# A change to a kernel

A Trainium2 kernel in Tile. Each change is traced through the code before it is run; then its result is given, and at the end why.

## The inputs

From the reference program:

~~~python
D_MODEL = 1024
BATCH = 1
SEQ = 1024
DEPTH = 1
CTX_LEN = 256
GRID_W = 64
CONV_K = 4
NORM_EPS = 1e-6
LRU_W = 1024
LRU_BLOCKS = 8
LRU_BW = LRU_W // LRU_BLOCKS
LRU_C = 8.0
GDN_HEADS = 8
GDN_DK = 128
GDN_DV = 128
GDN_CHUNK = 64
GDN_QKV = 2 * GDN_HEADS * GDN_DK + GDN_HEADS * GDN_DV
GDN_SCALE = GDN_DK ** -0.5
SSD_INNER = 1024
SSD_HEADDIM = 64
SSD_HEADS = SSD_INNER // SSD_HEADDIM
SSD_GROUPS = 2
SSD_STATE = 128
SSD_CHUNK = 128
SSD_XBC = SSD_INNER + 2 * SSD_GROUPS * SSD_STATE
N_BRANCH = 3
BRANCH_W = 1024
N_GROUPS = 4
EXPERTS_PER_GROUP = 8
N_EXPERTS = N_GROUPS * EXPERTS_PER_GROUP
TOP_K = 2
EXPERT_FF = 512
MOE_BLOCK = 128
IN_SIZES = (LRU_W, LRU_W, GDN_QKV, GDN_HEADS * GDN_DV, 2 * GDN_HEADS, 2 * GDN_HEADS,
            SSD_INNER, SSD_XBC, 2 * SSD_HEADS, N_BRANCH * D_MODEL)
IN_WIDTH = sum(IN_SIZES)
kernel_name = "hybrid_lru_gdn_ssd_hmoe_dit"
~~~

The reference program's inputs, by name, type and shape:

~~~text
x: float32 [1, 1024, 1024]
c: float32 [1, 1024]
ctx: float32 [1, 256, 1024]
c_ctx: float32 [1024]
w_mod: float32 [1, 1024, 6144]
b_mod: float32 [1, 6144]
norm1_w: float32 [1, 1024]
norm2_w: float32 [1, 1024]
w_in: float32 [1, 1024, 11840]
lru_conv_w: float32 [1, 4, 1024]
lru_conv_b: float32 [1, 1024]
lru_wa: float32 [1, 2, 8, 128, 128]
lru_ba: float32 [1, 2, 1024]
lru_wi: float32 [1, 2, 8, 128, 128]
lru_bi: float32 [1, 2, 1024]
lru_lambda: float32 [1, 2, 1024]
gdn_conv_w: float32 [1, 4, 3072]
gdn_a_log: float32 [1, 2, 8]
gdn_dt_bias: float32 [1, 2, 8]
gdn_norm_w: float32 [1, 128]
ssd_conv_w: float32 [1, 4, 1536]
ssd_conv_b: float32 [1, 1536]
ssd_a_log: float32 [1, 2, 16]
ssd_dt_bias: float32 [1, 2, 16]
ssd_d: float32 [1, 2, 16]
ssd_norm_w: float32 [1, 1024]
w_branch: float32 [1, 3, 1024, 1024]
w_out: float32 [1, 1024, 1024]
router_group_w: float32 [1, 1024, 4]
router_group_b: float32 [1, 4]
router_expert_w: float32 [1, 1024, 32]
router_expert_b: float32 [1, 32]
expert_w1: float32 [1, 32, 1024, 512]
expert_w3: float32 [1, 32, 1024, 512]
expert_w2: float32 [1, 32, 512, 1024]
final_norm_w: float32 [1024]
~~~

## The kernel

This version passes the check below. Parts that the changes do not touch are left out, as marked.

~~~python
from collections import deque
from contextlib import ExitStack
import numpy as np
import concourse.bacc as bacc
import concourse.bass as bass
import concourse.tile as tile
from concourse import mybir
from concourse.bass_utils import run_bass_kernel_spmd
F32 = mybir.dt.float32
F32R = mybir.dt.float32r
I32 = mybir.dt.int32
U32 = mybir.dt.uint32
# ... lines 13 to 16 left out
DRAM = bass.MemoryType.DRAM
P = 128
D = 1024
KT = D // P
# ... lines 21 to 31 left out
RAWS = 7
WB = 3
# ... lines 34 to 115 left out
CFIRST = True
CM = None
# ... lines 118 to 127 left out
        self.used = {}
# ... lines 129 to 198 left out
    def tile(self, shape, dt, tag=None, name=None, bufs=None):
        kw = {k: v for k, v in (("tag", tag), ("bufs", bufs)) if v}
        t = self.p.tile(shape, dt, name=name, **kw)
        q = self.old.setdefault(tag or name, deque())
        n = bufs or self.kw.get("bufs", 1)
        self.clk.avail[t.tensor.name] = self.clk.used.get(q.popleft(), 0.0) if tag and len(q) == n else self.floor
        q.append(t.tensor.name)
        self.names.append(t.tensor.name)
        return t
# ... lines 208 to 223 left out
class Core:
# ... lines 225 to 232 left out
        self.flags = set()
        self.live = [0, 0]
        self.gates = 0
    def pool(self, name, bufs=1, **kw):
        return self.ctx.enter_context(self.clk.pool(self.tc, name=name, bufs=bufs, **kw))
    def consts(self):
# ... lines 239 to 241 left out
        self.ident = cp.tile([P, P], F32, name="ident")
# ... lines 243 to 279 left out
    def mmblock(self, ps, hi, lo, rhs, n, mid=None, kouter=False, gate=None):
# ... lines 281 to 295 left out
    def run(self, jobs):
        for j in jobs:
# ... lines 298 to 301 left out
            hi, lo = self.ws.get()
# ... lines 303 to 328 left out
    def tick(self, idle=False):
# ... lines 330 to 343 left out
        if idle and not moved and self.post:
            later = [r + m for _, r, m in self.post if r + m > clk.now]
            assert later, "side tasks wait for each other"
            clk.t["tensor"] = min(later) + 1e-6
    def add(self, gen, first=False, margin=None):
        self.post.insert(0 if first else len(self.post), [gen, 0.0, MARGIN if margin is None else margin])
    def wait(self, *flags):
        while not all(f in self.flags for f in flags):
            yield True
    def take(self, pool, tag, n=1):
        while pool.used[tag] + n > pool.bufs[tag]:
            yield True
        pool.used[tag] += n
    def until(self, *flags):
        while not all(f in self.flags for f in flags):
# ... lines 359 to 394 left out
                    ps = self.aux.tile([P, 512], F32, tag="aux", name="pmr")
# ... lines 396 to 405 left out
    def start(self, xp):
# ... lines 407 to 432 left out
        for T in (4, 6):
# ... lines 434 to 452 left out
            ps = self.aux.tile([P, 512], F32, tag="aux", name="pst")[:, :len(xs) * P]
# ... lines 454 to 459 left out
        pt = pm[0]
# ... lines 461 to 470 left out
        def put(ps, h, k, c0, n, col, i):
            tmp = xp.tile([P, 512], F32, tag="tmp", name="tmp", bufs=3)[:, :n]
            hi, lo = [a[:, k, c0:c0 + n] for a in h]
            sc = dict(func=AF.Identity, scale=s1[:, k, col:col + 1], bias=m0[:, k, col:col + 1])
# ... lines 475 to 531 left out
        for _ in self.softplus(self.sp4, nl, lc, [P, 16], "lsp"):
# ... lines 533 to 535 left out
    def lru_conv(self, b, ps, wts):
# ... lines 537 to 541 left out
        yield from self.wait(("lx", b))
# ... lines 543 to 547 left out
        yield from self.wait(("ls", b, 0), ("ls", b, 1))
# ... lines 549 to 553 left out
        yield from self.wait(("ly", b))
# ... lines 555 to 558 left out
    def lru_scan(self, b, d, u, wts, hs):
# ... lines 560 to 568 left out
                pg = self.aux.tile([P, 512], F32, tag="aux", name="psg")
# ... lines 570 to 573 left out
        if b:
            yield from self.wait(("lt", b - 1, d))
        if d:
            yield from self.wait(("lg", b, 0))
# ... lines 578 to 596 left out
        yield from self.wait(("la", b, 1 - d))
# ... lines 598 to 651 left out
    def smalls(self, ps, n, t0, lat):
# ... lines 653 to 662 left out
        for i, v in enumerate(views):
            pa = self.aux.tile([P, 512], F32, tag="aux", name="pa")
# ... lines 665 to 679 left out
        if lat:
            yield from self.wait(("sm", False))
        ts = slice(t0, t0 + nt)
        nc.scalar.activation(out=t["beta"][:, ts, :], in_=raw[:, 0:nt, 0:16], func=AF.Sigmoid)
        for pre, c0, w, r0 in (("g", 16, 16, 0), ("s", 32, 32, 16)):
# ... lines 685 to 694 left out
            nc.vector.tensor_tensor(out=t[pre + "lo"][:, ts, :], in0=gn, in1=hi.bitcast(F32), op=ALU.subtract)
# ... lines 696 to 699 left out
                pc = self.aux.tile([P, 512], F32, tag="aux", name="pc")
# ... lines 701 to 705 left out
            pt = self.aux.tile([P, 512], F32, tag="aux", name="pt")
# ... lines 707 to 736 left out
    def ssd_block(self, b, ps, n, lat, dst, flag):
# ... lines 738 to 741 left out
        chan, tok, col = dst
# ... lines 743 to 757 left out
        if tok is not None:
            for t0 in range(0, n // P, 4):
                m = min(4, n // P - t0)
                yield from self.room()
                pt = self.aux.tile([P, 512], F32, tag="aux", name="ptr")
# ... lines 763 to 779 left out
        ps = self.aux.tile([P, 512], F32, tag="aux", name="pss")
        nc.tensor.matmul(ps, lhsT=bt, rhs=xd.rearrange("p a b -> p (a b)"), start=True, stop=True)
# ... lines 782 to 785 left out
    def ssd_ctx_jobs(self, g):
        ids = [BB + g] + [XB + 4 * g + i for i in range(4)]
        st = {}
        def states():
            yield from self.wait(("sm", False), *[("sc", b) for b in ids])
# ... lines 791 to 799 left out
        def done(b, ps, lat):
            if not st:
                if g:
                    self.until(("sst", 0))
                st["xs"] = self.sc.tile([P, 2, 512], F32, tag="xs", name="xsc")
                st["bt"] = self.sc.tile([P, 2, P], F32, tag="bt", name="btc")
# ... lines 806 to 817 left out
    def ssd_intra(self, g, T, s, t0):
# ... lines 819 to 823 left out
        pc = self.aux.tile([P, 512], F32, tag="aux", name="pcb")
# ... lines 825 to 832 left out
        for q in range(2):
            h0 = 8 * g + 4 * q
            gm = sp.tile([P, 4, 4, P], F32R, tag=f"gm{s}", name="gm")
# ... lines 836 to 844 left out
            pa = self.aux.tile([P, 512], F32, tag="aux", name="parg")
# ... lines 846 to 849 left out
            for h in range(4):
                nc.scalar.activation(out=t1[:, h, :], in_=cb[:, 0, :], func=AF.Copy,
                                     scale=t["ssp"][:, T + 2, h0 + h:h0 + h + 1])
# ... lines 853 to 863 left out
        py = self.aux.tile([P, 512], F32, tag="aux", name="py")
# ... lines 865 to 869 left out
    def ssd_scan(self, g, d, t0):
# ... lines 871 to 873 left out
        st = self.sst[g][d]
        sv = st.rearrange("p (a b) -> p a b", b=64)
        xs, ya = t0["xs"], t0["ya"]
        for k in range(8):
# ... lines 878 to 883 left out
            yield from self.wait(("si", g, T))
            ps = self.aux.tile([P, 512], F32, tag="aux", name="pcs")
# ... lines 886 to 894 left out
                ps = self.aux.tile([P, 512], F32, tag="aux", name="pss")
                nc.tensor.matmul(ps, lhsT=t0["bt"][:, T, :], rhs=xd.rearrange("p a b -> p (a b)"), start=True,
                                 stop=True)
# ... lines 898 to 901 left out
    def ssd_group(self, g, t0):
# ... lines 903 to 909 left out
        yield from self.wait(("ss", g, 0), ("ss", g, 1))
        self.flags.add(("sg", g))
    def ssd_gate(self, b, ps, ya):
# ... lines 913 to 920 left out
        for t0 in (0, 4):
            pt = self.aux.tile([P, 512], F32, tag="aux", name="ptz")
# ... lines 923 to 929 left out
    def ssd_final(self, g, ya):
        nc = self.nc
        sp = self.sp
        yield from self.wait(*[("sz", SZ + 4 * g + c) for c in range(4)])
        ss = sp.tile([P, 8], F32, tag="ss", name="ss")
        for T in range(8):
# ... lines 936 to 941 left out
        for T in range(8):
# ... lines 943 to 946 left out
        for c in range(4):
            yield from self.take(sp, "cv")
            o = sp.tile([P, SEQ], F32, tag="cv", name="o")
            ov = o.rearrange("p (r w) -> p w r", w=GW)
            for t0 in (0, 4):
                pt = self.aux.tile([P, 512], F32, tag="aux", name="pto")
                for i in range(4):
                    nc.tensor.transpose(pt[:, i * P:(i + 1) * P], ya[:, t0 + i, c * P:(c + 1) * P], self.ident)
                nc.scalar.activation(out=ov[:, 8 * t0:8 * t0 + 32, :], in_=pt.rearrange("p (w r) -> p w r", r=ROWS),
                                     func=AF.Copy, scale=self.pp["snw"][:, 4 * g + c:4 * g + c + 1])
                yield
            nc.sync.dma_start(out=self.br[2][4 * g + c], in_=o)
            sp.used["cv"] -= 1
        self.flags.add(("sf", g))
    def ssd_jobs(self, g, n):
# ... lines 962 to 974 left out
        def group():
            yield from self.wait(("sm", True), ("sst", g), *[("sl", b) for b in ids])
            if g:
                yield from self.wait(("sf", g - 1))
            t["ya"] = self.sp.tile([P, 8, 512], F32, tag="ya", name="ya")
            yield from self.ssd_group(g, t)
        def zs(b, ps, lat):
            self.add(self.ssd_gate(b, ps, t["ya"]))
        return [begin] + [(b, "lat", done) for b in ids] + [lambda: self.add(group())] + self.gate_jobs(n) + \
# ... lines 984 to 994 stand in the diff
            b |= dict.fromkeys([n for n in parts if n[0] == "u" or n[2] == "1"], 1)
            b |= {f"{n}{d}": 1 for d in range(2) for n in ("k2", "w", "S")}
        return BufPool(self.clk, tc, "gdn", b)
    def gdn_fixed(self, lat):
        nc = self.nc
        self.Yf = self.gx.tile([P, 2, 8, P], F32, name="Yf")
        nc.vector.memset(self.Yf, 0.0)
        self.tri = self.gx.tile([P, 2, 32], F32, name="tri")
        for q in range(4):
# ... lines 1004 to 1011 stand in the diff
        if n == CTX:
            yield
        self.nc.scalar.activation(out=out, in_=out, func=AF.Silu)
        yield
        self.flags.add(flag)
    def gdn_keys(self, bt, norms=True, keys=True):
        nc = self.nc
        g = self.gd
        yield from self.room()
        pk = self.aux.tile([P, 512], F32, tag="aux", name="pk")
        for e in range(4):
            nc.tensor.transpose(pk[:, e * P:(e + 1) * P], bt.kT(e), self.ident)
        if keys:
            bt.kt = g.tile([P, 4, P], F32, tag="kt", name="kt")
            nc.scalar.activation(out=bt.kt.rearrange("p t c -> p (t c)"), in_=pk, func=AF.Copy)
        if norms:
            jk = g.tile([P, 4, P], F32, tag="jk", name="jk")
            nc.scalar.activation(out=jk.rearrange("p t c -> p (t c)"), in_=pk, func=AF.Square)
            sk = g.tile([P, 4], F32, tag="sm", name="sk")
            nc.vector.tensor_reduce(out=sk, in_=jk, axis=AX.X, op=ALU.add)
            nc.vector.tensor_scalar(out=sk, in0=sk, scalar1=EPS, scalar2=None, op0=ALU.add)
            bt.nr = g.tile([P, 4], F32, tag="sm", name="nr")
            nc.scalar.activation(out=bt.nr, in_=sk, func=AF.Sqrt)
            nc.vector.reciprocal(out=sk, in_=sk)
            bt.D = g.tile([P, 2, 4], F32, tag="D", name="D")
# ... lines 1037 to 1039 left out
    def gdn_values(self, bt):
        nc = self.nc
        g = self.gd
        yield from self.room()
        pv = self.aux.tile([P, 512], F32, tag="aux", name="pv")
        for e in range(4):
            nc.tensor.transpose(pv[:, e * P:(e + 1) * P], bt.vT(e), self.ident)
        bt.vp = g.tile([P, 4, P], F32, tag="vp", name="vp")
        nc.vector.tensor_tensor(out=bt.vp, in0=pv.rearrange("p (t c) -> p t c", c=P),
                                in1=bt.nr.unsqueeze(2).to_broadcast([P, 4, P]), op=ALU.mult)
        yield
    def gdn_decays(self, bt):
        nc = self.nc
        g = self.gd
        pa = yield from self.bank("parg")
        for d in range(2):
            sg = 1 if d == 0 else -1
            for i, nm in enumerate(("ghi", "glo")):
                src = bt.sel(nm, d)
                src = src.bitcast(F32) if i == 0 else src
                gm = g.tile([P, 4, P], F32R, tag="gm", name="gm")
                nc.gpsimd.affine_select(out=gm, in_=src.unsqueeze(2).to_broadcast([P, 4, P]),
                                        pattern=[[0, 4], [sg, P]], compare_op=ALU.is_ge, fill=0.0, base=0,
                                        channel_multiplier=-sg)
                yield
                nc.tensor.matmul(pa, lhsT=self.mr[:, d, :], rhs=gm.rearrange("p a b -> p (a b)"),
                                 start=(d == 0 and i == 0), stop=(d == 1 and i == 1))
        dec = g.tile([P, 4, P], F32, tag="dec", name="dec")
        nc.scalar.activation(out=dec.rearrange("p a b -> p (a b)"), in_=pa, func=AF.Exp)
        self.aux.free(pa)
        yield
        if bt.lat:
            yield from self.wait(("gb", QB + bt.h))
            yield from self.room()
# ... lines 1074 to 1079 stand in the diff
        yield from self.room()
        pk = self.aux.tile([P, 4, P], F32, tag="aux", name="pkk")
        for e in range(4):
            nc.tensor.matmul(pk[:, e, :], lhsT=bt.kT(e), rhs=bt.kT(e), start=True, stop=True)
        nc.vector.tensor_tensor(out=dec, in0=pk, in1=dec, op=ALU.mult)
        yield
        yield from self.gdn_blocks(bt, dec)
        if bt.lat:
            yield from self.room()
            pq = self.aux.tile([P, 512], F32, tag="aux", name="pq")
            for e in range(4):
                nc.tensor.transpose(pq[:, e * P:(e + 1) * P], bt.qT(e), self.ident)
            jk = g.tile([P, 4, P], F32, tag="jk", name="jk")
            nc.scalar.activation(out=jk.rearrange("p t c -> p (t c)"), in_=pq, func=AF.Square)
            f = bt.T // 4
            if f == 0:
                bt.t["ssq"] = g.tile([P, 8], F32, tag="ssq", name="ssq")
            nc.vector.tensor_reduce(out=bt.t["ssq"][:, 4 * f:4 * f + 4], in_=jk, axis=AX.X, op=ALU.add)
            yield
    def gdn_blocks(self, bt, A):
# ... lines 1100 to 1102 left out
        if "B" not in bt.t:
            if n and n != 50:
                yield from self.wait(("gbd", n - 1))
            bt.t["B"] = [self.gd.tile(sh, F32, tag=nm, name=nm) for nm, sh in
                         (("Bd", [P, 2, 8, 32]), ("B32", [P, 8, 32]), ("B64", [P, 8, 64]))]
        Bd, B32, B64 = bt.t["B"]
        def put(out, d, r, c):
            nc.vector.tensor_tensor(out=out[r], in0=A[r, :, c], op=ALU.mult,
                                    in1=bt.D[r, d, :].unsqueeze(2).to_broadcast([r.stop - r.start, 4, c.stop - c.start]))
        for d in range(2):
            for q in range(4):
                r = slice(32 * q, 32 * q + 32)
                put(Bd[:, d, es, :], d, r, r)
            yield
        o = Bd[:, :, es, :]
        nc.vector.tensor_tensor(out=o, in0=o, in1=self.tri.unsqueeze(2).to_broadcast([P, 2, 4, 32]), op=ALU.mult)
        for d, a, b in ((0, 0, 1), (0, 2, 3), (1, 1, 0), (1, 3, 2)):
            put(B32[:, es, :], d, slice(32 * a, 32 * a + 32), slice(32 * b, 32 * b + 32))
        yield
        for d in range(2):
            put(B64[:, es, :], d, slice(64 * d, 64 * d + 64), slice(64 - 64 * d, 128 - 64 * d))
        yield
    def gdn_pre(self, bts):
# ... lines 1126 to 1129 left out
        for bt in bts:
            self.add(batch(bt))
        yield from self.wait(*[("ga", bt.id) for bt in bts])
        self.add(self.gdn_inverse(bts))
    def gdn_inverse(self, bts):
        nc = self.nc
        g = self.gd
        aux = self.aux
# ... lines 1138 to 1143 left out
        Bd, B32, B64 = bts[0].t["B"]
        Bo = t("Bo", 32)
# ... lines 1146 to 1172 left out
        Yq = t("Yq", 32)
# ... lines 1174 to 1177 left out
        Zq = t("Zq", 32)
# ... lines 1179 to 1188 left out
        p1 = aux.tile([P, 2, 8, 32], F32, tag="aux", name="p1")
# ... lines 1190 to 1194 left out
        py = aux.tile([P, 2, 8, 32], F32, tag="aux", name="py")
# ... lines 1196 to 1201 left out
        if bts[0].h:
            yield from self.wait(("gop", bts[0].id - 2, 1))
        Yf = self.Yf
        for i, bt in enumerate(bts):
# ... lines 1206 to 1219 left out
        p2 = aux.tile([P, 8, 32], F32, tag="aux", name="p2")
# ... lines 1221 to 1229 left out
        pb = yield from self.bank("po")
        po = pb[:, 0:2 * P].rearrange("p (a b) -> p a b", b=32)
        yield from self.room()
        pz = aux.tile([P, 8, 32], F32, tag="aux", name="pz")
# ... lines 1234 to 1252 left out
        p3 = aux.tile([P, 8, 64], F32, tag="aux", name="p3")
# ... lines 1254 to 1261 left out
        p4 = aux.tile([P, 8, 64], F32, tag="aux", name="p4")
# ... lines 1263 to 1268 left out
        g.used["Bq"] -= 1
        yield
        for bt in bts:
            self.flags.add(("gi", bt.id))
    def gdn_ops(self, bt, d, p, first=False):
        nc = self.nc
        g = self.gd
        W = None
        if not first:
            kg = g.tile([P, 4, P], F32, tag="jk", name="ktg")
            for e in range(4):
                nc.scalar.activation(out=kg[:, e, :], in_=bt.kt[:, e, :], func=AF.Copy, scale=bt.col("ge1", d, e))
            yield
            yield from self.room()
            pw = self.aux.tile([P, 4, P], F32, tag="aux", name="pw")
            for e in range(4):
                nc.tensor.matmul(pw[:, e, :], lhsT=kg[:, e, :], rhs=bt.Yf[:, d, e, :], start=True, stop=True)
            W = g.tile([P, 4, P], F32, tag=f"WT{p}{d}", name="WT")
            nc.scalar.activation(out=W, in_=pw, func=AF.Copy)
            yield
        yield from self.room()
        pu = self.aux.tile([P, 4, P], F32, tag="aux", name="pu")
        for e in range(4):
            nc.tensor.matmul(pu[:, e, :], lhsT=bt.Yf[:, d, e, :], rhs=bt.vp[:, e, :], start=True, stop=True)
        u = g.tile([P, 4, P], F32, tag=f"uD{p}{d}", name="uD")
        for e in range(4):
            nc.scalar.activation(out=u[:, e, :], in_=pu[:, e, :], func=AF.Copy, scale=bt.D[:, d, e:e + 1])
        yield
        bt.op[d] = (W, u)
    def gdn_head_ops(self, h, bts):
        if h > 1:
            yield from self.wait(("gch", h - 2))
        yield from self.wait(("gpre", h))
        for bt in bts:
            yield from self.gdn_keys(bt, norms=False)
        self.flags.add(("gkt", h))
        yield from self.wait(("gb", VB + h), *[("gop", 2 * h - 2, 1)] * (h > 0))
        for bt in bts:
            yield from self.gdn_values(bt)
        self.gd.used["vc"] -= 1
# ... lines 1309 to 1317 stand in the diff
            self.add(block(b, ps))
        def block(b, ps):
            yield from self.take(self.sc, "gv")
            u = self.sc.tile([P, CTX], F32, tag="gv", name="gv")
            yield from self.gdn_block(b - QB, ps, CTX, u, ("gc", b))
            self.nc.sync.dma_start(out=self.kvd[b - KB], in_=u)
            self.sc.used["gv"] -= 1
        return [(x + h, "ctx", done) for h in range(8) for x in (KB, VB)]
    def gdn_ctx_jobs(self):
        bts = {}
        def load(n, hb):
            a = self.gd.tile([P, 4, 2, P], F32, tag=n + "c", name="kvc")
# ... lines 1330 to 1333 left out
        def begin():
            for hb in (0, 4):
                t = {"k": load("k", hb)}
                bts[hb] = [Batch(self, t, False, T, hb, hb // 2 + T) for T in range(2)]
                self.add(pre(hb))
        def pre(hb):
            yield from self.take(self.gd, "vc")
            bts[hb][0].t["v"] = load("v", hb)
            if hb:
                yield from self.wait(("gp", hb - 4))
            yield from self.gdn_pre(bts[hb])
            for bt in bts[hb]:
                yield from self.gdn_values(bt)
            self.gd.used["vc"] -= 1
            self.flags.add(("gp", hb))
            yield from self.wait(*[("gi", bt.id) for bt in bts[hb]])
            for d in range(2):
                if hb:
                    yield from self.wait(("gs", hb - 4, d))
                for k in range(2):
                    yield from self.gdn_ops(bts[hb][k if d == 0 else 1 - k], d, k, k == 0)
                self.add(scan(hb, d))
            self.flags.add(("gop", 100 + hb // 2, 1))
        def scan(hb, d):
            nc, g = self.nc, self.gd
            S = g.tile([P, 4, P], F32, tag=f"S{d}", name="Sc")
            for k in range(2):
                bt = bts[hb][k if d == 0 else 1 - k]
                W, w = bt.op[d]
                k2 = g.tile([P, 4, P], F32, tag=f"k2{d}", name="k2")
                for e in range(4):
                    nc.scalar.activation(out=k2[:, e, :], in_=bt.kt[:, e, :], func=AF.Copy, scale=bt.col("ge2", d, e))
                if k:
                    yield
                    yield from self.room()
                    pw = self.aux.tile([P, 4, P], F32, tag="aux", name="pws")
                    for e in range(4):
                        nc.tensor.matmul(pw[:, e, :], lhsT=W[:, e, :], rhs=S[:, e, :], start=True, stop=True)
                    u, w = w, g.tile([P, 4, P], F32, tag=f"w{d}", name="w")
                    for e in range(4):
                        nc.vector.scalar_tensor_tensor(out=w[:, e, :], in0=pw[:, e, :], scalar=bt.D[:, d, e:e + 1],
                                                       in1=u[:, e, :], op0=ALU.mult, op1=ALU.add)
                yield
                yield from self.room()
                ps = self.aux.tile([P, 4, P], F32, tag="aux", name="pds")
                for e in range(4):
                    nc.tensor.matmul(ps[:, e, :], lhsT=k2[:, e, :], rhs=w[:, e, :], start=True, stop=True)
                if k == 0:
                    nc.vector.tensor_copy(out=S, in_=ps)
                else:
                    for e in range(4):
                        nc.vector.scalar_tensor_tensor(out=S[:, e, :], in0=S[:, e, :], scalar=bt.col("ge3", d, e),
                                                       in1=ps[:, e, :], op0=ALU.mult, op1=ALU.add)
                yield
            nc.scalar.dma_start(out=self.sgd[hb:hb + 4, d].rearrange("h p c -> p h c"), in_=S)
            self.flags.add(("gs", hb, d))
        return [begin]
    def gdn_chain(self, h, bts, og):
        nc = self.nc
        g = self.gd
        if h > 1:
            yield from self.wait(("gch", h - 2))
        st = [g.tile([P, P], F32, tag="S", name="S") for _ in range(2)]
        for d in range(2):
            nc.sync.dma_start(out=st[d], in_=self.sgd[h, d])
# ... lines 1399 to 1451 stand in the diff
        g = self.gd
        def part(x, c):
# ... lines 1454 to 1460 stand in the diff
            ms = g.tile([P, 4], F32, tag="ms", name="ms")
            nc.vector.tensor_reduce(out=ms, in_=jk, axis=AX.X, op=ALU.add)
            nc.vector.tensor_scalar(out=ms, in0=ms, scalar1=1.0 / P, scalar2=EPS * EPS * P, op0=ALU.mult, op1=ALU.add)
            m2 = ms.rearrange("p (q c) -> p q c", c=2)
            nc.vector.scalar_tensor_tensor(out=m2, in0=part(bts[0].t["ssq"], 2), scalar=EPS * P, in1=m2, op0=ALU.mult,
# ... lines 1466 to 1472 stand in the diff
            yield from self.room()
            pt = self.aux.tile([P, 512], F32, tag="aux", name="pot")
            for i in range(4):
                nc.tensor.transpose(pt[:, i * P:(i + 1) * P], o[:, i, :], self.ident)
            self.flags.add(("go", h, f))
            zv = part(zs[h], 256)
            nc.vector.scalar_tensor_tensor(out=zv, in0=pt.rearrange("p (q c) -> p q c", c=256), scalar=self.pp["gnw"],
                                           in1=zv, op0=ALU.mult, op1=ALU.mult)
# ... lines 1481 to 1483 left out
    def gdn_jobs(self, n):
        zs, bts = {}, {}
        def begin(h):
            if h > 2 and not LAZYK:
                self.until(("gch", h - 3))
            t = {}
            bts[h] = [Batch(self, t, True, 4 * f, h, 2 * h + f) for f in range(2)]
            self.add(pre(h))
            self.add(self.gdn_head_ops(h, bts[h]))
        def done(b, ps, lat):
            w, h = divmod(b - QB, 8)
# ... lines 1495 to 1502 stand in the diff
                yield from self.take(self.gd, "vc")
            t[n] = self.gd.tile([P, SEQ], F32, tag="vc" if w == 2 else n, name=n + "T")
            yield from self.gdn_block(b - QB, ps, SEQ, t[n], ("gb", b))
        def pre(h):
            if h:
                yield from self.wait(("gpre", h - 1))
            yield from self.wait(("gb", KB + h))
            yield from self.gdn_pre(bts[h])
# ... lines 1511 to 1515 left out
        def zblock(h, ps):
            if h:
                yield from self.wait(("gh", h - 1))
            zs[h] = z = self.gd.tile([P, SEQ], F32, tag="gz", name="gz")
            self.nc.scalar.activation(out=z, in_=ps, func=AF.Silu)
            self.give(ps)
            self.flags.add(("gz", h))
        def head(h):
            og = {}
            self.add(self.gdn_chain(h, bts[h], og), CFIRST, CM)
            self.add(self.gdn_out(h, bts[h], og, zs), OFIRST)
# ... lines 1527 to 1534 left out
    def split(self, hi, lo, src, scale=1.0):
        nc = self.nc
        nc.scalar.activation(out=hi, in_=src, func=AF.Copy, scale=scale)
        if scale == 1.0:
            self.cnt += 1
            eng = nc.gpsimd if self.cnt % 3 == 0 else nc.vector
            eng.tensor_tensor(out=lo, in0=src, in1=hi.bitcast(F32), op=ALU.subtract)
        else:
            nc.vector.scalar_tensor_tensor(out=lo, in0=src, scalar=scale, in1=hi.bitcast(F32), op0=ALU.mult,
                                           op1=ALU.subtract)
# ... lines 1545 to 1548 left out
        raw = pool.tile([P, SEQ], F32, tag="st", name="st", bufs=2)
# ... lines 1550 to 1556 left out
    def merge(self, cur):
# ... lines 1558 to 1562 left out
        for k in range(3):
            nx = []
            for j in range(KT):
                hi, lo = self.ws.get()
# ... lines 1567 to 1592 left out
    def out_proj(self, acc):
# ... lines 1594 to 1613 left out
            xt = mg.tile([P, D], F32, tag="st", name="xt", bufs=2)
# ... lines 1615 to 1627 left out
        def router(T, h):
            hT = mg.tile([P, KT, P], F32, tag="hT", name="hT", bufs=1)
            for f in range(2):
                pt = self.aux.tile([P, 512], F32, tag="aux", name="pth")
# ... lines 1632 to 1635 left out
            pl = self.aux.tile([P, 512], F32, tag="aux", name="pl")
# ... lines 1637 to 1640 left out
            pr = self.aux.tile([P, 512], F32, tag="aux", name="plt")
            nc.tensor.transpose(pr[:, 0:36], lt, self.ident[0:36, 0:36])
            nc.vector.tensor_tensor(out=self.lg[:, T, :], in0=pr[:, 0:36], in1=rb, op=ALU.add)
        for T in range(8):
# ... lines 1645 to 1712 left out
        for T in range(n):
# ... lines 1714 to 1733 left out
    def route(self, rp):
# ... lines 1735 to 1742 left out
        pl = self.aux.tile([P, 512], F32, tag="aux", name="ple")
        pt = self.aux.tile([P, 512], F32, tag="aux", name="ptot")
# ... lines 1745 to 1769 left out
        one, ov, sc, col, dbl, ob, nx = [t([32], x) for x in ("one", "ov", "sc", "col", "dbl", "ob", "nx")]
# ... lines 1771 to 1782 left out
        col = ab[:, 0]
# ... lines 1784 to 1798 left out
        px = self.aux.tile([P, 512], F32, tag="aux", name="pidx")
# ... lines 1800 to 1825 left out
        pe = self.aux.tile([P, 512], F32, tag="aux", name="pexp")
# ... lines 1827 to 1842 left out
    def xsplit(self, xg, n):
# ... lines 1844 to 1846 left out
        lo = pool.tile([P, n, P], F32R, tag=f"xl{n}", name="xl", bufs=2)
        for f in range(n // 4):
            pt = self.pst.tile([P, 512], F32, tag="pst", name="pst")
# ... lines 1850 to 1859 left out
    def wsplit(self, raw, pool_lo):
# ... lines 1861 to 1863 left out
        lo = self.ep.tile([P, 2048], F32R, tag="wl", name="wl", bufs=WB)
# ... lines 1865 to 1874 left out
        for _ in range(2):
# ... lines 1876 to 1894 left out
    def expert_down(self, st, xs, cols, last=False):
        nc = self.nc
        ps = [[self.psh.tile([P, FF], F32, tag="bank", name="psy", bufs=6) for _ in range(2)] for _ in xs]
# ... lines 1898 to 1907 left out
        for y, col in zip(ps, cols):
# ... lines 1909 to 1953 left out
    def experts(self, st):
# ... lines 1955 to 1959 left out
        def take(v):
            x = []
            for _ in vis[v]:
                i = self.taken
                self.taken += 1
                x.append(self.xsplit(self.xg[i % 2], 8))
                if todo:
                    g = todo.popleft()
                    self.xgather(g, self.idx[:, seq[g]:seq[g] + 1])
            return x
# ... lines 1970 to 1974 left out
        for e in range(NE + 1):
            gx = [self.xsplit(a, 4) for a in g] if e else None
# ... lines 1977 to 1997 left out
    def combine(self, out):
# ... lines 1999 to 2001 left out
        for T in range(8):
            if T < RAWS:
                y.append(self.ep.tile([P, 2, D], F32, tag="raw", name="y", bufs=RAWS))
            else:
                y.append(self.ep.tile([P, 2, D], F32, tag="wh", name="y", bufs=WB))
            nc.sync.dma_start(out=y[T], in_=ys[T * P:(T + 1) * P])
        ss = self.x2p.tile([P, 8, 2], F32, name="fss")
        def weigh(T):
            nc.scalar.activation(out=y[T][:, 0, :], in_=y[T][:, 0, :], func=AF.Copy, scale=self.wt[:, 0, T:T + 1])
            nc.vector.scalar_tensor_tensor(out=y[T][:, 0, :], in0=y[T][:, 1, :], scalar=self.wt[:, 1, T:T + 1],
                                           in1=y[T][:, 0, :], op0=ALU.mult, op1=ALU.add)
        def add(T):
            x2 = self.x2[:, T, :]
            eng = nc.vector if T == 7 else nc.gpsimd
            eng.tensor_tensor(out=x2, in0=x2, in1=y[T][:, 0, :], op=ALU.add)
            nc.scalar.activation(out=y[T][:, 1, :], in_=x2, func=AF.Square, accum_out=ss[:, T, 0:1])
# ... lines 2018 to 2025 left out
                    f(T)
def build(tc, io, out=None, stages=("lru", "ssd", "gdn", "moe"), dbg=None):
    with ExitStack() as ctx:
        c = Core(tc, io, ctx)
        with tc.manual_schedule():
            c.consts()
            dr = c.pool("dram", space=DRAM)
# ... lines 2033 to 2038 stand in the diff
            c.h2 = dr.tile([SEQ, D], F32, name="h2")
            c.ys = dr.tile([2 * SEQ, D], F32, name="ys")
            phase1(c, tc, io, stages)
            if "moe" in stages:
                phase2(c, tc, io, out)
            if dbg:
                dbg(c)
G = {"mix": [0,1,2,2,2,2,2,2,2,2,2,2,2,2,1,0], "lru": 4, "gc": 6, "ssd": [2, 2, 0],
     "gdn": [0, 0, 0, 0, 0, 0, 1, 4, 3]}
def phase1(c, tc, io, stages):
    J = {"sm": c.small_job(), "lru": [], "gc": [], "ssd": [], "gdn": []}
# ... lines 2050 to 2065 left out
    order = [j for n in ("sm", "lru", "gc", "ssd", "gdn", "tail") for j in J[n] if not callable(j)]
    srcs = [io["w_in"][b] for b, _, _ in order]
# ... lines 2068 to 2070 left out
    with c.clk.pool(tc, name="w", bufs=1, side="right") as c.wp, ExitStack() as psum, ExitStack() as right:
        c.ppool = psum.enter_context(c.clk.pool(tc, name="pj", bufs=2, space=PSUM))
        c.aux = Banks(c, psum.enter_context(c.clk.pool(tc, name="aux", bufs=1, space=PSUM)), 4)
        with c.clk.pool(tc, name="hl", bufs=1) as hlp:
            c.hl = (hlp.tile([P, KT, SEQ], F32R, name="hhi"), hlp.tile([P, KT, SEQ], F32R, name="hlo"))
            with c.clk.pool(tc, name="sm", bufs=1) as c.sm:
                with c.clk.pool(tc, name="hc", bufs=1) as hcp:
                    c.hc = (hcp.tile([P, KT, CTX], F32R, name="chi"), hcp.tile([P, KT, CTX], F32R, name="clo"))
                    c.ws = WBlocks(c, srcs)
                    with ExitStack() as c.sqs:
                        c.sq = c.sqs.enter_context(c.clk.pool(tc, name="sq", bufs=1, side="right"))
                        with c.clk.pool(tc, name="st0", bufs=1, side="right") as xp:
                            c.start(xp)
                            c.run(J["sm"])
                        with c.clk.pool(tc, name="lru", bufs=2) as c.lp, BufPool(c.clk, tc, "ssc", SSC_BUFS) as c.sc, \
                                c.clk.pool(tc, name="wx", bufs=1) as wx:
                            c.ws.extra(wx, sum(not callable(j) for j in J["sm"] + J["lru"]))
                            c.run(J["lru"])
                            c.drain()
                with c.clk.pool(tc, name="gp", bufs=2) as c.gp, c.clk.pool(tc, name="gx", bufs=1) as c.gx, \
                        c.gdn_pool(tc, False) as c.gd:
# ... lines 2092 to 2094 left out
                        c.drain()
                with c.clk.pool(tc, name="gp", bufs=2) as c.gp, BufPool(c.clk, tc, "ssd", SSD_BUFS) as c.sp:
                    c.run(J["ssd"])
                    c.drain()
            with c.clk.pool(tc, name="gx", bufs=1) as c.gx, c.gdn_pool(tc, True) as c.gd:
                c.gp = Shared(c.gd, "jk")
                if "gdn" in stages:
                    c.gdn_fixed(True)
# ... lines 2103 to 2109 stand in the diff
                cur = []
                if "moe" in stages:
                    c.add(c.stage_branch(0, cur))
                c.run(J["tail"])
                c.drain()
        if "moe" not in stages:
            return
        c.x2p = c.pool("x2p")
# ... lines 2118 to 2121 left out
def phase2(c, tc, io, out):
    with ExitStack() as ctx:
# ... lines 2124 to 2127 left out
        st = c.expert_stream()
# ... lines 2129 to 2133 left out
        with c.clk.pool(tc, name="pst", bufs=2, space=PSUM) as c.pst, \
                c.clk.pool(tc, name="psh", bufs=1, space=PSUM) as c.psh, c.clk.pool(tc, name="eq", bufs=1) as c.eq:
            c.experts(st)
        c.combine(out)
class Batch:
    def __init__(self, core, t, lat, T, h, i):
        self.c, self.t, self.lat, self.T, self.h = core, t, lat, T, h
# ... lines 2141 to 2146 left out
    def qT(self, e):
        return self.t["q"][:, self.cols(e)]
# ... lines 2149 to 2155 left out
    def col(self, name, d, e):
        a = self.c.t[name]
        if self.lat:
            return a[:, 2 + self.T + e, 8 * d + self.h:8 * d + self.h + 1]
        return a[:, self.T, 8 * d + self.h + e:8 * d + self.h + e + 1]
# ... lines 2161 to 2164 left out
        self.free = RAWS
# ... lines 2166 to 2192 left out
class WBlocks:
# ... lines 2194 to 2199 left out
        self.free = {"raw": [(core.wp, "raw")], "w": [(core.wp, "0"), (core.wp, "1")]}
# ... lines 2201 to 2206 left out
        for i, (p, _) in enumerate(f):
# ... lines 2208 to 2210 left out
    def fill(self, steps=100):
        nc = self.c.nc
        more = True
        while more:
            more = False
            if self.raw and steps:
# ... lines 2217 to 2219 left out
                if w:
                    hi, lo = [w[0].tile([P, KT, P], F32R, tag=x + w[1], name=x, bufs=1) for x in ("whi", "wlo")]
# ... lines 2222 to 2243 left out
        hi, lo, self.cur = self.out.popleft()
        self.fill()
        return hi, lo
class Banks:
# ... lines 2248 to 2250 left out
        self.held = [False] * n
    def nfree(self):
        return self.held.count(False)
    def free_at(self):
        used = self.c.clk.used
        return min(used.get(n, 0.0) for n, h in zip(self.name, self.held) if not h)
    def tile(self, shape, dt, tag, name, hold=False):
        used = self.c.clk.used
        i = min((i for i, h in enumerate(self.held) if not h), key=lambda i: used.get(self.name[i], 0.0))
        ps = self.pool.tile(shape, dt, tag=f"{tag}{i}", name=name)
        self.name[i] = ps.tensor.name
        self.held[i] = hold
        return ps
    def hold(self, name):
        return self.tile([P, 512], F32, "aux", name, True)
    def free(self, ps):
        self.held[self.name.index(ps.tensor.name)] = False
# ... lines 2268 to 2270 left out
        self.bufs = bufs
        self.used = dict.fromkeys(bufs, 0)
# ... lines 2273 to 2277 left out
    def tile(self, shape, dt, tag, name, bufs=None):
        return self.p.tile(shape, dt, tag=tag, name=name, bufs=bufs or self.bufs[tag])
# ... lines 2280 to 2282 left out
    def tile(self, shape, dt, tag, name):
        return self.p.tile(shape, dt, tag=self.tag, name=name)
# ... lines 2285 to 2300 left out
~~~

## The check

Each version is built for the chip and then run in the instruction-level simulator with its race detector on. The run must end, and the outputs must be finite and agree with the reference within bounds. A version can fail by a data race, a semaphore race, a deadlock, NaN or inf, wrong values, a read of memory that it has not written, or a refusal by the build. The simulator fills memory that was never written with NaN and refuses most reads of bytes that still belong to an earlier tile. Tile gives a tile its slot at its first write; tiles of one tag take their slots in the order in which the code first writes them, while other ready work may be reordered; a deadlock over slots is found when the kernel is built.

## Change 1, to the kernel above

~~~diff
--- before.py
+++ after.py
@@ -984,11 +984,11 @@
             [lambda: self.until(("sg", g))] + [(SZ + 4 * g + i, "lat", zs) for i in range(4)] + \
             [lambda: self.add(self.ssd_final(g, t["ya"]))]
     def gdn_pool(self, tc, lat):
-        b = {"D": 8, "sm": 8, "dec": 2, "gm": 2, "vc": 1, "Bd": 1, "B32": 2, "B64": 2, "jk": 2} | dict.fromkeys(("Bq", "Bo", "Yq", "Zq"), 1)
+        b = {"D": 8, "sm": 8, "dec": 2, "gm": 1, "vc": 1, "Bd": 1, "B32": 2, "B64": 2, "jk": 2} | dict.fromkeys(("Bq", "Bo", "Yq", "Zq"), 1)
         parts = [f"{n}{p}{d}" for n in ("WT", "uD") for p in range(2) for d in range(2)]
         if lat:
-            b |= {"kt": 4, "vp": 2, "k": 2, "q": 3, "at": 6, "o": 3, "ms": 2, "ssq": 4, "S": 4, "gz": 1}
-            b |= dict.fromkeys(parts, 1)
+            b |= {"kt": 4, "vp": 2, "k": 2, "q": 2, "at": 5, "o": 3, "ms": 2, "ssq": 4, "S": 4, "gz": 1}
+            b |= dict.fromkeys(parts, 1) | dict.fromkeys([f"qs{p}{d}" for p in range(2) for d in range(2)], 1)
             b |= {f"{n}{d}": 1 for d in range(2) for n in ("k2", "am", "w")}
         else:
             b |= {"kt": 4, "vp": 4, "kc": 2}
@@ -1004,8 +1004,13 @@
             r = slice(32 * q, 32 * q + 32)
             nc.scalar.dma_start(out=self.tri[r], in_=self.io["masks"][r, 3:5, r])
         if lat:
-            self.chb = self.aux.hold("ch")
-            self.ch = self.chb.rearrange("p (d a b) -> p d a b", a=2, b=P)
+            self.chb = [self.aux.hold("ch") for _ in range(2)]
+            self.ch = [b.rearrange("p (a b) -> p a b", b=P) for b in self.chb]
+            pt = self.aux.tile([P, 512], F32, tag="aux", name="pe1")
+            nc.tensor.transpose(pt[:, 0:P], self.t["ge1"][:, 2:10, :].rearrange("p t c -> p (t c)"), self.ident)
+            e = self.gx.tile([P, P], F32, name="e1r")
+            nc.scalar.activation(out=e, in_=pt[:, 0:P], func=AF.Copy, scale=-1.0)
+            nc.sync.dma_start(out=self.e1d, in_=e)
     def gdn_block(self, cb, ps, n, out, flag):
         yield from self.conv(out, ps[:, :n], self.pp["gcw"][:, 4 * cb:4 * cb + 4], None, n)
         self.give(ps)
@@ -1074,6 +1079,7 @@
             pq = self.aux.tile([P, 4, P], F32, tag="aux", name="pqk")
             for e in range(4):
                 nc.tensor.matmul(pq[:, e, :], lhsT=bt.kT(e), rhs=bt.qT(e), start=True, stop=True)
+            yield from self.take(g, "at")
             bt.at = g.tile([P, 4, P], F32, tag="at", name="at")
             nc.vector.tensor_tensor(out=bt.at, in0=pq, in1=dec, op=ALU.mult)
             yield
@@ -1309,9 +1315,20 @@
         yield from self.wait(*[("gi", bt.id) for bt in bts])
         for p in range(2):
             if h:
-                yield from self.wait(*([("gch", h - 1)] if p else [("gk3", h - 1, d) for d in range(2)]))
+                yield from self.wait(*([("gch", h - 1)] if p else [("gk3", h - 1)]))
+            qs = [self.gd.tile([P, 4, P], F32, tag=f"qs{p}{d}", name="qs") for d in range(2)]
+            e1 = self.e1d.rearrange("(t c) p -> t c p", c=16)
             for d in range(2):
-                yield from self.gdn_ops(bts[d if p == 0 else 1 - d], d, p)
+                f = d if p == 0 else 1 - d
+                self.nc.sync.dma_start(out=qs[d], in_=e1[4 * f:4 * f + 4, 8 * d + h, :].unsqueeze(0).to_broadcast([P, 4, P]))
+            yield
+            for d in range(2):
+                bt = bts[d if p == 0 else 1 - d]
+                yield from self.gdn_ops(bt, d, p)
+                self.nc.vector.tensor_tensor(out=qs[d].rearrange("p t c -> p (t c)"), in0=qs[d].rearrange("p t c -> p (t c)"),
+                                             in1=bt.t["q"][:, bt.T * P:(bt.T + 4) * P], op=ALU.mult)
+                bt.op[d] += (qs[d],)
+            yield
             self.flags.add(("gop", 2 * h, p))
     def gdn_ctx_proj(self):
         def done(b, ps, lat):
@@ -1399,53 +1416,50 @@
         if h:
             yield from self.wait(("gch", h - 1))
         yield from self.wait(("gop", 2 * h, 0))
-        seen = set()
-        def out(T):
-            f = int(2 <= T < 6)
+        pa, pb = self.ch
+        for k in range(8):
+            if k == 2 and h:
+                yield from self.wait(("go", h - 1, 0))
+            if k == 4:
+                yield from self.wait(("gop", 2 * h, 1))
+            lo = min(k, 7 - k)
+            f = lo // 2
             if f not in og:
                 og[f] = g.tile([P, 4, P], F32, tag="o", name="o")
-            return og[f][:, T - 2 if f else T % 4, :]
-        def scan(d):
-            S = st[d]
-            ps, po = [self.ch[:, d, i, :] for i in range(2)]
-            for k in range(8):
+            o = og[f][:, 1:3, :] if lo % 2 else og[f][:, 0:4:3, :]
+            sc = []
+            for d in range(2):
                 T = 7 - k if d else k
-                if k == 2 and h:
-                    yield from self.wait(("go", h - 1, 0))
-                if k == 4:
-                    yield from self.wait(("gop", 2 * h, 1))
-                bt, e, o, first = bts[T // 4], T % 4, out(T), T not in seen
-                seen.add(T)
-                W, u = bt.op[d]
-                nc.tensor.matmul(ps, lhsT=W[:, e, :], rhs=S, start=True, stop=True)
-                nc.tensor.matmul(po, lhsT=bt.qT(e), rhs=S, start=True, stop=True)
-                k2, am, w = [g.tile([P, P], F32, tag=f"{n}{d}", name=n) for n in ("k2", "am", "w")]
+                bt, e = bts[T // 4], T % 4
+                nc.tensor.matmul(pa[:, d, :], lhsT=bt.op[d][0][:, e, :], rhs=st[d], start=True, stop=True)
+                sc.append((d, T, bt, e, [g.tile([P, P], F32, tag=f"{n}{d}", name=n) for n in ("k2", "am", "w")]))
+            for d, T, bt, e, (k2, am, w) in sc:
                 nc.scalar.activation(out=k2, in_=bt.kt[:, e, :], func=AF.Copy, scale=bt.col("ge2", d, e))
                 sg = 1 if d == 0 else -1
                 nc.gpsimd.affine_select(out=am, in_=bt.at[:, e, :], pattern=[[sg, P]], compare_op=ALU.is_ge, fill=0.0,
                                         base=0, channel_multiplier=-sg)
-                nc.vector.scalar_tensor_tensor(out=w, in0=ps, scalar=bt.D[:, d, e:e + 1], in1=u[:, e, :], op0=ALU.mult,
-                                               op1=ALU.add)
-                ne1 = bt.col("ge1", d, e)
-                if first:
-                    nc.scalar.activation(out=o, in_=po, func=AF.Copy, scale=ne1)
-                else:
-                    nc.vector.scalar_tensor_tensor(out=o, in0=po, scalar=ne1, in1=o, op0=ALU.mult, op1=ALU.add)
-                yield
-                nc.tensor.matmul(ps, lhsT=k2, rhs=w, start=True, stop=True)
-                nc.tensor.matmul(po, lhsT=am, rhs=w, start=True, stop=True)
-                nc.vector.scalar_tensor_tensor(out=S, in0=S, scalar=bt.col("ge3", d, e), in1=ps, op0=ALU.mult,
-                                               op1=ALU.add)
-                nc.vector.tensor_tensor(out=o, in0=o, in1=po, op=ALU.subtract)
-                yield
-                if k == 3:
-                    self.flags.add(("gk3", h, d))
-                if k == 5:
-                    self.flags.add(("gmid", h, d))
-            self.flags.add(("gsc", h, d))
-        self.add(scan(1), CFIRST, CM)
-        yield from scan(0)
-        yield from self.wait(("gsc", h, 1))
+                nc.vector.scalar_tensor_tensor(out=w, in0=pa[:, d, :], scalar=bt.D[:, d, e:e + 1],
+                                               in1=bt.op[d][1][:, e, :], op0=ALU.mult, op1=ALU.add)
+            yield
+            for d, T, bt, e, (k2, am, w) in sc:
+                nc.tensor.matmul(pa[:, 2 + d, :], lhsT=k2, rhs=w, start=True, stop=True)
+            for d, T, bt, e, (k2, am, w) in sc:
+                i = int(T > 3)
+                nc.tensor.matmul(pb[:, i, :], lhsT=bt.op[d][2][:, e, :], rhs=st[d], start=True, stop=False)
+                nc.tensor.matmul(pb[:, i, :], lhsT=am, rhs=w, start=False, stop=True)
+            for d, T, bt, e, _ in sc:
+                nc.vector.scalar_tensor_tensor(out=st[d], in0=st[d], scalar=bt.col("ge3", d, e), in1=pa[:, 2 + d, :],
+                                               op0=ALU.mult, op1=ALU.add)
+            if k < 4:
+                nc.scalar.activation(out=o, in_=pb[:, 0:2, :], func=AF.Copy)
+            else:
+                nc.vector.tensor_tensor(out=o, in0=o, in1=pb[:, 0:2, :], op=ALU.add)
+            yield
+            if k == 3:
+                self.flags.add(("gk3", h))
+            if k == 5:
+                self.flags.add(("gmid", h))
+        g.used["at"] -= 2
         self.flags.add(("gch", h))
     def gdn_out(self, h, bts, og, zs):
         nc = self.nc
@@ -1454,7 +1468,7 @@
             x = x.rearrange("p (q c) -> p q c", c=c)
             return x[:, 1:3, :] if f else x[:, 0:4:3, :]
         for f in (1, 0):
-            yield from self.wait(*([("gmid", h, 0), ("gmid", h, 1)] if f else [("gch", h)]))
+            yield from self.wait(*([("gmid", h)] if f else [("gch", h)]))
             o = og[f]
             jk = g.tile([P, 4, P], F32, tag="jk", name="jk")
             nc.scalar.activation(out=jk, in_=o, func=AF.Square)
@@ -1466,7 +1480,6 @@
                                            op1=ALU.add)
             nc.scalar.activation(out=ms, in_=ms, func=AF.Sqrt)
             nc.vector.reciprocal(out=ms, in_=ms)
-            nc.vector.tensor_scalar(out=ms, in0=ms, scalar1=-1.0, scalar2=None, op0=ALU.mult)
             nc.vector.tensor_tensor(out=o, in0=o, in1=ms.unsqueeze(2).to_broadcast([P, 4, P]), op=ALU.mult)
             yield
             yield from self.wait(("gz", h))
@@ -1495,8 +1508,8 @@
             self.add(block(b, ps, w, h, bts[h][0].t))
         def block(b, ps, w, h, t):
             n = ("q", "k", "v")[w]
-            if w == 0 and h > 2:
-                yield from self.wait(("gch", h - 3))
+            if w == 0 and h > 1:
+                yield from self.wait(("gop", 2 * h - 4, 1))
             if w == 1 and h > 1:
                 yield from self.wait(("gkt", h - 2))
             if w == 2:
@@ -2033,6 +2046,7 @@
             c.br = [dr.tile([KT, P, SEQ], F32, name=f"br{i}") for i in range(3)]
             c.gate = dr.tile([24, P, SEQ], F32, name="gate")
             c.kvd = dr.tile([16, P, CTX], F32, name="kvd")
+            c.e1d = dr.tile([P, P], F32, name="e1d")
             c.sgd = dr.tile([8, 2, P, P], F32, name="sgd")
             c.modrow = dr.tile([4, D], F32, name="modrow")
             c.x2d = dr.tile([SEQ, D], F32, name="x2d")
@@ -2103,7 +2117,8 @@
                 c.run(J["gdn"])
                 c.drain()
                 if "gdn" in stages:
-                    c.aux.free(c.chb)
+                    for b in c.chb:
+                        c.aux.free(b)
             if "moe" in stages:
                 c.ma = right.enter_context(c.clk.pool(tc, name="ma", bufs=1, side="right"))
             with c.clk.pool(tc, name="gp", bufs=2) as c.gp, c.clk.pool(tc, name="st", bufs=1) as c.mg:
~~~

### Trace

1. Hunks in order.
   - `gdn_pool`: `gm` 2→1, `q` 3→2, `at` 6→5, four new `qs{p}{d}` tags.
   - `gdn_fixed`: two held aux banks instead of one; a transpose of `ge1` goes through `e1r` to DRAM `e1d`.
   - `gdn_decays`: a `take` on `at`, between the `pqk` matmuls and their reader.
   - `gdn_head_ops`: `qs` loaded by DMA, multiplied by q, appended to `bt.op[d]`; flag `gk3` loses its d.
   - `gdn_chain`: both directions in one loop over banks `pa`, `pb`; `at` given back.
   - `gdn_out`: `gmid` loses d, the negation goes.
   - The q block's wait changes; `e1d` is declared; both banks are freed.

2. Space for lat: `qs` adds 4 × 2048 = 8192 bytes per partition and `e1r` adds 512. `gm` gives back 2048, `q` 4096, `at` 2048, which is 8192. Growth is 512 bytes; the pool total cannot be formed from the printed lines.

3. Are the `e1d` indices right? `ge1[:, 2:10, :]` is 8 × 16 = 128 columns, so row 16t+c of the transpose holds column (2+t, c). The reader takes `e1[4 * f:4 * f + 4, 8 * d + h, :]`, while `col` names `a[:, 2 + self.T + e, 8 * d + self.h]` with T = 4f. They match. `e1d` is written in `gdn_fixed(True)`, before `c.run(J["gdn"])`, and both accesses are tracked DRAM tile accesses. The transpose writes PSUM, ScalarE moves it to SBUF and the DMA leaves from SBUF, which the PSUM rules permit.

4. Signs. The old o was ge1·qS − am·w, followed by −1 in `ms`. The new `e1r` has `scale=-1.0`, so `pb` holds −ge1·qS + am·w, and the negation of `ms` is removed. Scaling column p of qT by ge1[p] equals the old per-partition scale on the output. The values agree.

5. Output placement by hand.
   - k=0: lo=0, f=0, columns 0 and 3, for T=0 and T=7.
   - k=2: f=1, columns 0 and 3, for T=2 and 5, as in the old T−2.
   - k=3: columns 1 and 2, for T=3 and 4.
   - k=4: lo=3; d=0 has T=4, i=1 and d=1 has T=3, i=0, so `pb[:, 0]` is T=3 and goes to column 1.
   - k=7: T=7 at i=1, T=0 at i=0, columns 0 and 3.
   Every first touch is at k<4 as a copy, later ones add. After k=5, f=1 is complete, which is where `gmid` is set.

6. Could the two accumulation groups in `pb` clear each other? The Trainium skill (PSUM) says that a first matmul clears the bits of its whole bank on the 32-partition quadrants that it writes, here all four. The code runs start and stop of one `i` before the start of the other, so the first sum is complete when its bits go; its data stays. In `pa` every matmul is start and stop alone. Readers on DVE and ScalarE share these banks with TensorE, and Tile orders same-bank pairs. `tensor_tensor` has one PSUM input.

7. `qs` reuse. `qs00` and `qs01` of head h+1 are loaded after `("gk3", h)`, set after k=3; p=1 ones after `gch`. The readers of op p=0 are bts[0] for d=0 and bts[1] for d=1 during k<4, which is the pairing of `bts[d if p == 0 else 1 - d]`. The tile has all its old readers emitted before its next write. This closes.

8. q at two slots. Head h waits on `("gop", 2 * h - 4, 1)`, set when head h−2 has multiplied all its `qs`; the chain no longer reads q. The `pqk` and `pq` readers lie in `gdn_decays`, ahead of the inverse that `gop` needs, as far as the printed waits show. This closes with that reservation.

9. `gm` at one slot. Each batch writes `gm`, yields, then issues the matmul. If batches A and B interleave, Pool has A0, B0, A1, B1, and each slot change needs the previous matmul. With PE order A0, B0 there is no cycle; the reversed order would be one. Batches are added A then B, and A's `gm` is ready first on Pool. The body of `tick` is left out, so the order is likely, not shown.

10. `at` at five slots. Head h takes two, returned by `g.used["at"] -= 2` at `gch`. Heads h−2 and h−1 hold 4; batch 0 of h takes the fifth; batch 1 finds 5 + 1 > 5 and yields until `gch(h-2)`. Can it arrive earlier than that? `pqk` of h needs q of h, which now needs only `gop(2h-4, 1)`. That flag needs `gch(h-3)`, yet chain h−2 itself starts its k=0 at `gch(h-3)` and waits for the same `gop` before k=4. So q of h may be released while chain h−2 has at least four steps left. `begin` too asks at most for `gch(h-3)`. The yield is reachable.

11. What stands open across that yield? `pq = self.aux.tile([P, 4, P], F32, tag="aux", name="pqk")` is not held: `tile` has `hold=False`. Its four matmuls are emitted, then `take` yields, and the reader `nc.vector.tensor_tensor(out=bt.at, in0=pq, ...)` is emitted only later. Elsewhere, aux banks kept across yields are held, as `self.bank` does for `parg` and `po`.

12. Following it: of four aux banks two are held by `chb`. `Banks.tile` picks the unheld bank with the smallest `used`, and nothing marks `pq`'s bank as awaiting a reader. Batch 0 alone goes on to `pkk` and the `pq` transpose tile, and `head_ops` of h−1 uses more. One lands on `pq`'s tag with its single slot. Its first PE write waits for the release of `pq`, hence for the DVE op not yet emitted.

13. That DVE op is emitted after `gch(h-2)`, which follows chain matmuls queued on PE behind the blocked one. Their DVE consumers stand ahead of the reader of `pq` in the DVE order under `manual_schedule`. PE waits on DVE, DVE waits on PE: a slot cycle, found at build.

14. Weighing. Arithmetic, indices, bank bits and `qs` reuse close. The fault is the unheld `pq` across `take`; it bites only if batch 1 of some head reaches it ahead of `gch(h-2)`, and the job order that decides this is left out. Five slots for two per head make that somewhat more likely than not over eight heads. The `gm` order is a lesser risk of the same class. Forecast: a deadlock over slots at build, with a pass remaining quite possible if the chain keeps ahead.

Verdict before the run: it deadlocks (chance of passing: 45 in 100).

### Result

The version deadlocked.

~~~text
DeadlockException: Deadlock detected!
Tile qs_10810 (needed by I-10812, InstDMACopy from kernel.py::215) is waiting for a slot of tag 'qs10' of pool 'gdn' (bufs=1); all of that tag's slots are held by qs_10099.
Tile am_10748 (needed by I-10755, InstTensorScalarAffineSelect from kernel.py::215) is waiting for a slot of tag 'am0' of pool 'gdn' (bufs=1); all of that tag's slots are held by am_10660.
Tile pw_10672 (needed by I-10673, InstMatmult from kernel.py::215) is waiting for a slot of tag 'aux1' of pool 'aux' (bufs=1); all of that tag's slots are held by pqk_10601.
If the tiles on a line above must be live at the same time, raise bufs= for their tag or give some of them another tag.
  line 2310, in kernel: with tile.TileContext(nc) as tc:
~~~

## Trying a fix

Steps 11 to 13 found this fault. The message's third line gives it: `pw_10672` waits for `aux1`, held by `pqk_10601`, whose reader follows the yielding `take`. The `am_10748` and `qs_10810` lines wait on likely consequences. The repair must take `at` before `pqk` gets its bank.

~~~diff
--- before.py
+++ after.py
@@ -1076,9 +1076,9 @@
         if bt.lat:
             yield from self.wait(("gb", QB + bt.h))
+            yield from self.take(g, "at")
             yield from self.room()
             pq = self.aux.tile([P, 4, P], F32, tag="aux", name="pqk")
             for e in range(4):
                 nc.tensor.matmul(pq[:, e, :], lhsT=bt.kT(e), rhs=bt.qT(e), start=True, stop=True)
-            yield from self.take(g, "at")
             bt.at = g.tile([P, 4, P], F32, tag="at", name="at")
             nc.vector.tensor_tensor(out=bt.at, in0=pq, in1=dec, op=ALU.mult)
~~~

No yield now stands between the `pqk` matmuls and their reader, so no other generator can claim that bank in between. `parg` is already freed when `take` waits; only `dec` is kept, one per batch in two slots, and `gch` of head h-2 needs neither batch of head h. The count of `at` and the space are unchanged. The main remaining risk is `gm` at one slot, if the order of two batches reverses in a later head; no line of the message names it. Chance of passing: 77 in 100.

The patched version passed the check.

The pass confirms that `gm` at one slot and the grown pools also build and run together; no run tested those hunks alone, and the patched version was not run on a chip. The patch cures the fault. It gives up starting `pqk` before an `at` is free. "only `dec` is kept" is too narrow: `bt.D`, which `gdn_blocks` reads later, is live too, likely already written, with `bt.nr`. That `gch` needs neither batch rests partly on left-out job order. "The repair must take `at` before `pqk` gets its bank" is too strong: holding the bank until its reader would also keep other tiles out of it, but that was not tried, and with two of four banks already held it might starve other work.

## Why change 1 failed

The rule that decides is that of slots: a slot goes to a new tile only when its holder's last use is over. An unheld bank is safe from this fault where its writer and its reader are emitted with no yield and no other claim on an aux bank between them. Across a yield another generator may claim it, since `Banks.tile` looks at `held` and `used`, not at readers still to come. The claim deadlocks when, as here, the missing reader in turn needs work queued behind the new tile's blocked write. Before the change no `take` stood there: `room` came first, and writer and reader followed without a yield.

On a chip. The build stops while the instructions are being ordered, so no program exists and nothing reaches a chip.

The trace in hindsight. The forecast was right, and by the real cause: steps 10 to 13, with step 11 decisive. The message settles step 12's doubt about which tile takes the bank: it is `pw` of `gdn_ops`, likely for another head. A claim on the bank before its reader also bears out that the yield is reached, which step 14 left open because the job order is left out. Step 9's worry about `gm`, which rested on the omitted `tick`, did not come true in the patched version, which keeps one slot and passed. That version also built with step 2's growth, 8192 + 512 − 8192 = 512 bytes, and with step 8's q wait as the change wrote it. One passing order does not prove every order of the batches safe.

To carry over. When a change adds a wait that can yield, check whether an unheld PSUM tile already written still lacks its reader; put such a wait before the tile is allocated, or hold the bank until the reader is emitted if enough banks remain for the work that the wait needs.
